# A change to a kernel

A Trainium2 kernel in raw Bass. Each change is traced through the code before it is run; then its result is given, and at the end why.

## The inputs

From the reference program:

~~~python
D_MODEL = 1024
BATCH = 1
SEQ = 128
DEPTH = 1
DEC_BATCH = 1
DEC_SEQ = 1024
PAST_LEN = 256
GRID_W = 64
N_RET_HEADS = 4
RET_DK = 256
RET_DV = 256
D_RET = N_RET_HEADS * RET_DV
D_QK = N_RET_HEADS * RET_DK
D_CONV = 1024
CONV_WIDTH = 31
D_FF = 2816
FFN_CONV_WIDTH = 3
CHUNK = 128
ROPE_BASE = 10000.0
EPS = 1e-6
GN_EPS = 1e-5
IN_COLS = 2 * D_QK + 2 * D_RET + 2 * D_CONV + 2 * D_MODEL
kernel_name = 'retention_conformer_convffn_dit_step'
_drawn_inputs = setup_inputs
def setup_inputs(seed: int = 0) -> dict:
    key = jax.random.key(seed)
    ks = jax.random.split(key, 32)
    def nrm(k, shape, scale):
        return jax.random.normal(k, shape, jnp.float32) * scale
    gamma = 1.0 - 2.0 ** (-5.0 - np.arange(N_RET_HEADS))
    base_logit = jnp.asarray(np.log(gamma) - np.log1p(-gamma), dtype=jnp.float32)
    st_shape = (DEC_BATCH, DEPTH, N_RET_HEADS, RET_DK, RET_DV)
    return {
        'x_prompt': nrm(ks[0], (BATCH, SEQ, D_MODEL), 1.0),
        'x_sample': nrm(ks[1], (DEC_BATCH, DEC_SEQ, D_MODEL), 1.0),
        'state_ret_fwd': nrm(ks[2], st_shape, 0.5),
        'state_ret_bwd': nrm(ks[3], st_shape, 0.5),
        'c': nrm(ks[4], (DEC_BATCH, D_MODEL), 1.0),
        'c_ctx': nrm(ks[5], (D_MODEL,), 1.0),
        'norm1_pre': 1.0 + nrm(ks[6], (DEPTH, D_MODEL), 0.1),
        'norm1_post': 1.0 + nrm(ks[7], (DEPTH, D_MODEL), 0.1),
        'norm2_pre': 1.0 + nrm(ks[8], (DEPTH, D_MODEL), 0.1),
        'norm2_post': 1.0 + nrm(ks[9], (DEPTH, D_MODEL), 0.1),
        'ada_w': nrm(ks[10], (DEPTH, D_MODEL, 6 * D_MODEL), D_MODEL ** -0.5),
        'ada_b': nrm(ks[11], (DEPTH, 6 * D_MODEL), 0.02),
        'w_in': nrm(ks[12], (DEPTH, D_MODEL, IN_COLS), D_MODEL ** -0.5),
        'ret_decay_fwd': base_logit[None] + nrm(ks[13], (DEPTH, N_RET_HEADS), 0.1),
        'ret_decay_bwd': base_logit[None] + nrm(ks[14], (DEPTH, N_RET_HEADS), 0.1),
        'ret_gn_w': 1.0 + nrm(ks[15], (DEPTH, D_RET), 0.1),
        'ret_w_out': nrm(ks[16], (DEPTH, D_RET, D_MODEL), D_RET ** -0.5),
        'conv_dw_w': nrm(ks[17], (DEPTH, CONV_WIDTH, D_CONV), CONV_WIDTH ** -0.5),
        'conv_dw_b': nrm(ks[18], (DEPTH, D_CONV), 0.02),
        'conv_ln_w': 1.0 + nrm(ks[19], (DEPTH, D_CONV), 0.1),
        'conv_ln_b': nrm(ks[20], (DEPTH, D_CONV), 0.02),
        'conv_w_out': nrm(ks[21], (DEPTH, D_CONV, D_MODEL), D_CONV ** -0.5),
        'w_mix_out': nrm(ks[22], (DEPTH, D_MODEL, D_MODEL), D_MODEL ** -0.5),
        'ffn_w_up': nrm(ks[23], (DEPTH, D_MODEL, 2 * D_FF), D_MODEL ** -0.5),
        'ffn_dw_w': nrm(ks[24], (DEPTH, FFN_CONV_WIDTH, 2 * D_FF), FFN_CONV_WIDTH ** -0.5),
        'ffn_dw_b': nrm(ks[25], (DEPTH, 2 * D_FF), 0.02),
        'ffn_w_down': nrm(ks[26], (DEPTH, D_FF, D_MODEL), D_FF ** -0.5),
    }
def setup_inputs(seed=0):
    import zlib
    import numpy as np
    out = dict(_drawn_inputs(seed))
    spreads = {}
    factors = {'state_ret_fwd': 27.526,
     'state_ret_bwd': 31.468,
     'conv_dw_b': 6.225,
     'conv_ln_b': 8.0,
     'ffn_dw_b': 5.188}
    for name, (base, spread) in spreads.items():
        noise = np.random.default_rng([zlib.crc32(name.encode()), seed]).standard_normal(out[name].shape)
        drawn = base * np.exp(spread * noise) if base else spread * noise
        out[name] = __import__('jax').numpy.asarray(drawn.astype(out[name].dtype))
    for name, factor in factors.items():
        out[name] = (out[name] * factor).astype(out[name].dtype)
    return out
~~~

## The kernel

This version passes the check below. Parts that the changes do not touch are left out, as marked.

~~~python
from contextlib import ExitStack
import numpy as np
import concourse.bass as bass
from concourse import mybir
P = 128
D = 1024
KT = D // P
LAT, CTX = 1024, 128
T = LAT + CTX
NT = T // P
NL = LAT // P
TG = 384
# ... lines 13 to 18 left out
FF = 2816
FKT = FF // P
# ... lines 21 to 25 left out
HT = T // 2
QT = HT // 2
# ... lines 28 to 51 left out
def build(nc, a, out_xp, out_xs, out_sf, out_sb):
# ... lines 53 to 57 left out
    with ctx:
# ... lines 59 to 70 left out
        mod = sb("mod", [P, 48, 2])
# ... lines 72 to 114 left out
        cs = s1("cs", [P, KT, 2])
# ... lines 116 to 124 left out
        ada_w = s1("ada_w", [P, 2, KT, P])
# ... lines 126 to 209 left out
        after = [Region((wa_at + W_SLOT, wa_at + 3 * W_SLOT)), Region((wa_at + 4 * W_SLOT, wa_at + 7 * W_SLOT)),
                 Region((wb_at, wb_at + 2 * W_SLOT))]
# ... lines 212 to 225 left out
        ps = ctx.enter_context(nc.psum_tensor("ps", [P, 8, 512], F32))
# ... lines 227 to 243 left out
        ada = a["ada_w"][0].rearrange("(k p) n -> p k n", p=P)
# ... lines 245 to 261 left out
        q.ada_used = sem("ada_used")
# ... lines 263 to 268 left out
        q.hT_lo = sem("hT_lo")
# ... lines 270 to 277 left out
        q.adaU_ok = sem("adaU_ok")
# ... lines 279 to 379 left out
        ada_in = [q.ada_in0, q.ada_in1]
# ... lines 381 to 432 left out
        TAP_KINDS = [(0, 0), (0, 1)] + [(1, 0), (1, 1)]
        def c0_no(j, kind):
            return 2 * j + (kind + 1 if j < PLAIN else 2 - kind)
        def tap_no(j, kind):
            return 4 * c0_no(j, kind)
        T_1, T_2, T_3, T_4 = range(4)
        T_DONE = (8, 10, 13, 14)
        T_SPLIT = (T_2, T_3, T_4, T_1)
        N_PASS, N_CH = 3, 3 * FKT
        def d_bank(n):
            return 2 * (n % 4)
        def d_raw_in(c):
            return wl_in[c % 4], wl_base[c % 4] + 16 * (FKT // 2) + 16 * (c // 4 + 1)
        def g_in(c):
            return tile_in[c % 4], tile_base[c % 4] + 16 * (c // 4 + 1)
        D_TAIL = N_CH - 4
        def d_done(c, tt):
            return 3 * c + tt + 1 if c < D_TAIL else 3 * D_TAIL + 4 * tt + (c - D_TAIL) + 1
        def d_free(c):
            return 3 * c + 3
        def e_sum(n):
            p, x = divmod(n, 3)
            return 6 * p + x + 1 if p < 2 else 12 + 2 * x + 1
        def e_rooted(n):
            p, x = divmod(n, 3)
            return 6 * p + 3 + x + 1 if p < 2 else 12 + 2 * x + 2
        def y_no(n):
            return 7 * (FKT - PLAIN) + n + 1
        def op_src(o):
            if o < 4 * PLAIN:
                j, x = divmod(o, 4)
                return j, x, F_raw[2 * (j % 2) + x // 2][:, (x % 2) * 512:(x % 2 + 1) * 512].rearrange("p (k n) -> p k n", k=4)
            j, x = divmod(o - 4 * PLAIN, 7)
            j += PLAIN
            if x in (U_S1, U_S2, U_S3, U_S4):
                return j, x, {U_S1: E1, U_S2: E2, U_S3: E3, U_S4: E1}[x][:, :, :]
            kind, kh = {U_A11: (0, 0), U_A12: (0, 1), U_A22: (1, 1)}[x]
            return j, x, F_raw[2 * (j % 2) + kind][:, kh * 512:(kh + 1) * 512].rearrange("p (k n) -> p k n", k=4)
        W_GATE0, N_STEP = 2, HEADS * NT
        gate_of, n_gate = {}, W_GATE0
        for s_ in [-8, -7, -6, -5, -4, -2, -1] + list(range(N_STEP)):
            gate_of[s_] = n_gate
            n_gate += 1
        GATE_TAIL = list(range(n_gate, 48))
        def piece(s):
            h, j = s // NT + 1, s % NT
            return h * 8 + j if h < HEADS and j < 8 else None
        def fpiece(n):
            h, j = divmod(n, NT)
            return h * 8 + j if 0 <= n < N_STEP and j < 8 else None
        def cross_no(n):
            h, j = divmod(n, NT)
            return h * 8 + j - 1 if 0 <= n < N_STEP and j else None
        def chunk_of(n):
            return (n % NT - 1) % NT
        def crosses(n):
            return sum(cross_no(m) is not None for m in range(n + 1))
        sb_slot = {(0, c): c for c in range(NL)}
        for h_ in range(1, HEADS):
            sb_slot[h_, NL - 1] = 8 if h_ == 1 else sb_slot[h_ - 2, NL - 1]
            for m in range(1, NL):
# ... lines 494 to 499 stand in the diff
                  16: [("eps", 2), ("scale", 1)], 18: [("scale", 2)], 19: [("split", 0)], 21: [("split", 1)], 23: [("split", 2)]}
        LN_ACT = {6: [("square", 0)], 7: [("square", 1)], 9: [("square", 2)], 12: [("root", 0)], 13: [("root", 1)],
                  14: [("silu", 0)], 16: [("root", 2)], 17: [("silu", 1)], 20: [("silu", 2)]}
        LN_POOL = {0: [("mean", 2)], 1: [("square", 0), ("square", 1)], 2: [("square", 2)]}
        LN_SUM_MEAN, LN_SUM_SQ = (1, 2, 3), (4, 5, 6)
        ln_done = {}
        for plan in (LN_DVE, LN_ACT):
            made = [x for e in sorted(plan) for x in plan[e] if x[0] not in ("split", "silu")]
            ln_done.update({x: n + 1 for n, x in enumerate(made)})
        XT_LAST = (16 * 5, 16 * 4)
        MIX_ORDER = [(0, 0), (1, 0), (0, 1), (1, 1)] + [(t, half) for t in range(2, NT) for half in range(2)]
        LO_ON_DVE = (18, 19)
        def mixed(t):
            return MIX_ORDER.index((t, 1)) + 1
        def mix_banks(t):
            return (4, 6) if t % 2 == 0 else (6, 8)
        def turn_banks(t):
            return (2, 4) if t < NT - 1 else (6, 8)
        block = ctx.enter_context(nc.Block())
        @block.sync
        def _(sp):
            r = 0
            for name in ("c", "c_ctx", "norm1_pre", "norm2_pre", "conv_ln_w", "conv_ln_b", "conv_dw_b",
                         "norm1_post", "norm2_post", "ada_b"):
                v = a[name]
                v = (v if len(v.shape) == 1 else v[0]).rearrange("(k p) -> k p", p=P)
                n = v.shape[0]
                if name == "ada_b":
                    assert r == V_ADAB
                sp.dma_start(rows[r:r + n, 0, :], v).then_inc(q.vec_in, 16)
                r += n
            fw = a["ffn_dw_w"][0].rearrange("w (j p) -> (w j) p", p=P)
            fb = a["ffn_dw_b"][0].rearrange("(j p) -> j p", p=P)
            cw = a["conv_dw_w"][0].rearrange("w (k p) -> (w k) p", p=P)
            sp.dma_start(rows[0:88, 1, :], fw[0:88, :]).then_inc(q.vec_in, 16)
            sp.dma_start(rows[0:44, 2, :], fw[88:132, :]).then_inc(q.vec_in, 16)
            sp.dma_start(rows[44:88, 2, :], fb).then_inc(q.vec_in, 16)
            sp.dma_start(rows[0:124, 3, :], cw[0:124, :]).then_inc(q.vec_in, 16)
            sp.dma_start(rows[0:124, 4, :], cw[124:248, :]).then_inc(q.vec_in, 16)
            xs = a["x_sample"][0].rearrange("(t p) d -> p t d", p=P)
            sp.dma_start(x_all[:, 0:NL, :], xs).then_inc(x_in, 16)
            sp.dma_start(x_all[:, NL, :], a["x_prompt"][0]).then_inc(x_in, 16)
            for n in range(8):
                if n >= 2:
                    sp.wait_ge(ada_in[n % 2], 16 * (n // 2))
                sp.dma_start(ada_p[:, n, :, :], ada[:, :, n * 2 * P:(n + 1) * 2 * P]).then_inc(ada_in[n % 2], 16)
            def row_of(c):
                return gain_d[c * KT:(c + 1) * KT, :].rearrange("k p -> (k p)").partition_broadcast(P)
            wr, wc, wx = (a[n][0].rearrange("(k p) n -> p k n", p=P) for n in ("ret_w_out", "conv_w_out", "w_mix_out"))
            def m_chunk(n):
                if n == 0:
                    sp.wait_ge(q.w_lo, 64)
                if n >= 3:
                    sp.wait_ge(q.w_lo, N_L + n - 2)
                dst = W_raw[:, n % 3, :]
                if n < 16:
                    w, m = (wr, n) if n < 8 else (wc, n - 8)
                    sp.dma_start(dst.rearrange("p (k n) -> p k n", k=KT), w[:, :, m * P:(m + 1) * P]).then_inc(wr_in[n % 3], 16)
                else:
                    half, j = (n - 16) // 4, (n - 16) % 4
                    sp.dma_start(dst.rearrange("p (k n) -> p k n", k=2),
                                 wx[:, 2 * j:2 * j + 2, half * 512:(half + 1) * 512]).then_inc(wr_in[n % 3], 16)
            def chunk_load(n):
# ... lines 563 to 566 left out
                if m >= 0 or n % 6 < 2:
                    s, t = ((5, 4)[n % 6], n // 6) if m < 0 else (6 + m // 8, m % 8)
                    col = s * 1024 + t * P
                    sp.dma_start(chunk_raw(n).rearrange("p (k n) -> p k n", k=KT), w_in_p[:, :, col:col + P]).then_inc(done, 16)
# ... lines 571 to 610 left out
            sp.wait_ge(q.ada_used, 48)
# ... lines 612 to 622 left out
            for s in range(-NT, N_STEP):
                b = piece(s)
                if b is not None and b + 3 < 32:
# ... lines 626 to 695 left out
            def raw_load(j):
# ... lines 697 to 700 left out
                for kind in range(2):
                    x = 2 * (j % 2) + kind
                    col = j * P + kind * FF
                    sp.dma_start(F_raw[x][:, :].rearrange("p (k n) -> p k n", k=KT), wu[:, :, col:col + P]).then_inc(wl_in[x], 16)
# ... lines 705 to 711 left out
                    sp.wait_ge(q.w_lo, N_LM + N_OP + c - 3)
                sp.dma_start(F_raw[c % 4][:, :], wd[:, c % FKT, :]).then_inc(wl_in[c % 4], 16)
            def down_g(c):
                p, k = divmod(c, FKT)
                if c == 0:
                    sp.wait_ge(q.f_ps, product_no(FKT - 1, U_S1))
                if p == 0:
                    sp.wait_ge(q.g_st, 16 * (k + 1))
                if c >= 4:
                    sp.wait_ge(q.dg_lo, c - 3)
                sp.dma_start(g_raw[c % 4][:, :], g_d[k, :, p * TG:(p + 1) * TG]).then_inc(tile_in[c % 4], 16)
            for t in range(2, NT - 1):
                xt_load(t)
                if t == 2:
                    sp.wait_ge(q.mt_ev, 16 * NTG)
                    raw_load(0)
                if t == 3:
                    raw_load(1)
            sp.wait_ge(q.t_dve, 5 * (NL - 1) + XN2)
            rows_load(1)
            xt_load(NT - 1)
            for s_, n in ((xt_st[0], 5), (xt_st[1], 4)):
                sp.wait_ge(s_, 16 * n)
            sp.sem_inc(q.mem_free, 1)
            raw_load(2)
            for j in range(FKT - 2):
                g_store(j)
                if j + 3 < FKT:
                    raw_load(j + 3)
            down_raw(0)
            down_raw(1)
            g_store(FKT - 2)
            down_raw(2)
            down_raw(3)
            for c in range(4):
                down_g(c)
            def out_store(t):
                sp.wait_ge(q.e_o, t + 1)
                dst = out_xs[0, t * P:(t + 1) * P, :] if t < NL else out_xp[0]
                sp.dma_start(dst, x2t[:, t, :]).then_inc(q.out_st, 16)
            for c in range(4, N_CH):
                down_raw(c)
                down_g(c)
                p, k = divmod(c, FKT)
                if c == 6:
                    g_store(FKT - 1)
                if c == 7:
                    for cond in range(2):
                        sp.dma_start(g2_row[:, cond, :], row_of(2 + cond)).then_inc(q.row_in, 16)
                if 8 <= c < 8 + NT:
                    t = c - 8
                    if t >= 2:
                        sp.wait_ge(xt_in[t % 2], XT_LAST[t % 2] + 16 * (t // 2))
                    sp.dma_start(x2t[:, t, :], x2_d[t]).then_inc(xt_in[t % 2], 16)
                if p and k in (14, 16, 18):
                    out_store(3 * (p - 1) + (k - 14) // 2)
            for t in range(6, NT):
                out_store(t)
            sp.wait_ge(q.out_st, 16 * NT)
            sp.wait_ge(q.st_fs, 16 * HEADS)
            sp.wait_ge(q.st_bs, 16 * HEADS)
        @block.tensor
# ... lines 774 to 780 stand in the diff
                        pe.wait_ge(ready, k + 1)
# ... lines 782 to 787 stand in the diff
            pe.transpose(ps[:, 7, 0:120], rows[0:120, 0, :], ident[0:120, 0:120]).then_inc(q.vecT, 1)
            pe.transpose(ps[:, 5, 0:88], rows[0:88, 1, :], ident[0:88, 0:88]).then_inc(q.vecT, 1)
            pe.transpose(ps[:, 5, 128:216], rows[0:88, 2, :], ident[0:88, 0:88]).then_inc(q.vecT, 1)
# ... lines 791 to 801 stand in the diff
                    last = mm(ps[0:2, n // 2, (n % 2) * 256:(n % 2 + 1) * 256], cs[:, k, :], ada_p[:, n, k, :], k == 0, k == KT - 1)
            last.then_inc(q.vecT, 1)
            for m in range(16):
                if m == 0:
                    pe.wait_ge(q.vec_ok, 6)
                pe.transpose(ps[:, 6, 2 * m:2 * m + 2], mod_row[0:2, m * P:(m + 1) * P], ident[0:2, 0:2]).then_inc(q.ada_used, 1)
            for k in range(KT):
                if k == 0:
                    pe.wait_ge(q.xn_ok, NT)
                    pe.wait_ge(q.vec_ok, 6)
                if k >= 2:
                    pe.wait_ge(q.hT_f, k - 1)
                for t in range(NT):
                    last = pe.transpose(ps[:, 3 * (k % 2) + t // 4, (t % 4) * P:(t % 4 + 1) * P],
                                        x_all[:, t, k * P:(k + 1) * P], ident[:, :])
# ... lines 817 to 822 stand in the diff
                pe.wait_ge(q.w_lo, n + 1)
                for g in range(NTG):
                    if i:
                        t = 6 + g if e == 0 else 3 + g
                        pe.wait_ge((q.qk_evac, q.vg_evac)[(i - 1) % 2], NT * ((i - 1) // 2) + t + 1)
# ... lines 828 to 840 stand in the diff
                    if t < 6:
                        pe.wait_ge(q.u_evac, 2 * i + 1 + t // 3)
                    else:
                        pe.wait_ge((q.qk_evac, q.vg_evac)[g], NT * h + t - 5)
                    o = ps[:, t % 6, :]
                    for k in range(KT):
                        n = 6 * i + 2 + k // 2
                        if t == 0 and k % 2 == 0:
                            pe.wait_ge(q.w_lo, n + 1)
# ... lines 850 to 856 stand in the diff
                u_tile(i, 1)
                q_half(i)
            def gate_part(x, half):
                m, g = divmod(x, 3)
                slot = chunk_slot(N_S1 + m)
                if half == 0:
                    if g == 0:
                        pe.wait_ge(q.w_lo, N_S1 + m + 1)
                    if x >= 2:
                        pe.wait_ge(q.g_ev, x - 1)
                    else:
                        pe.wait_ge(q.vg_evac, N_STEP)
                tiles = slice(g * TG // P, (g + 1) * TG // P)
                wh, wl = (y[slot].rearrange("p (k n) -> p k n", k=KT) for y in (w_hi, w_lo))
                o = ps[:, x % 2, 0:TG].rearrange("p (t n) -> p t n", n=P)
                for k in range(4 * half, 4 * half + 4):
                    mm(o, wh[:, k, :], A_hi[:, tiles, k, :], k == 0, False)
                    mm(o, wh[:, k, :], A_lo[:, tiles, k, :], False, False)
                    last = mm(o, wl[:, k, :], A_hi[:, tiles, k, :], False, k == KT - 1)
                if half:
                    last.then_inc(q.g_ps, 1)
            def three(o, x_hi, x_lo, y_hi, y_lo, start, stop):
                mm(o, x_hi, y_hi, start, False)
                mm(o, x_hi, y_lo, False, False)
                return mm(o, x_lo, y_hi, False, stop)
            def outer_b(b):
                pe.wait_ge(q.kb_klo, b + 1)
                pe.wait_ge(q.kb_vlo, b + 1)
                if b:
                    pe.wait_ge(q.st_ev, (b - 1) // 8 * 2 + 1)
                    if (b - 1) % 8:
                        pe.wait_ge(q.Sb_ok, (b - 1) // 8 * 7 + (b - 1) % 8)
                for k in range(2):
                    kk = slice(k * P, (k + 1) * P)
                    last = three(ps[:, 7, k * 256:(k + 1) * 256], kb_hi[:, kk], kb_lo[:, kk], vb_hi[:, :], vb_lo[:, :], True, True)
                last.then_inc(q.Pb_ps, 1)
            def outer_f(f):
                h, j = divmod(f, 8)
                pe.wait_ge(q.kf_klo, f + 1)
                pe.wait_ge(q.kf_vlo, f + 1)
                if f == 0:
                    pe.wait_ge(q.gain, 2)
                else:
                    pe.wait_ge(q.st_ev, (f - 1) // 8 * 2 + 2)
                    if (f - 1) % 8:
                        pe.wait_ge(q.Sf_ok, (f - 1) // 8 * 7 + (f - 1) % 8)
                for k in range(2):
                    kk = slice(k * P, (k + 1) * P)
                    last = three(ps[:, 6, k * 256:(k + 1) * 256], kf_hi[:, kk], kf_lo[:, kk], vf_hi[:, :], vf_lo[:, :], True, True)
                last.then_inc(q.Pf_ps, 1)
            def turn(n):
                pe.wait_ge(tile_in[n % 5], 16 * (n // 5 + 1))
                if n:
                    pe.wait_ge(q.T_lo_ok, n)
                for x in range(4):
                    last = pe.transpose(ps[:, 2, x * P:(x + 1) * P], qt[:, n % 5, x // 2, (x % 2) * P:(x % 2 + 1) * P], ident[:, :])
                last.then_inc(q.T_ps, 1)
            def qk_of(x, n):
                return [[x[:, n % 2, (2 * w + k) * P:(2 * w + k + 1) * P] for k in range(2)] for w in range(2)]
            def scores(n):
                (qh, kh), (ql, kl) = qk_of(T_hi, n), qk_of(T_lo, n)
# ... lines 918 to 922 left out
                for k in range(2):
                    o = ps[:, 3, 0:P]
                    mm(o, kh[k], qh[k], k == 0, False)
                    mm(o, kh[k], ql[k], False, False)
                    last = mm(o, kl[k], qh[k], False, k == 1)
                last.then_inc(q.sc_ps, 1)
            def cross(n):
# ... lines 930 to 935 left out
                for k in range(2):
                    o = ps[:, 4, :]
                    mm(o, qh[k], S_hi[:, k, :], k == 0, False)
                    mm(o, qh[k], S_lo[:, k, :], False, False)
                    last = mm(o, ql[k], S_hi[:, k, :], False, k == 1)
                last.then_inc(q.cr_ps, 1)
# ... lines 942 to 948 left out
            def turned(n):
# ... lines 950 to 953 left out
                for k in range(2):
                    last = pe.transpose(ps[:, 3, (1 + k) * P:(2 + k) * P], o_r[:, n % 2, k * P:(k + 1) * P], ident[:, :])
                last.then_inc(q.rT_ps, 1)
# ... lines 957 to 959 left out
            for s in range(-NT, N_STEP):
                if cross_no(s) is not None:
                    cross(s)
                if piece(s) is not None:
# ... lines 964 to 973 left out
                if fpiece(s + 1) is not None:
# ... lines 975 to 994 left out
            def tile(n):
                hi, lo = (r_hi, r_lo) if n < 8 else (c_hi, c_lo)
                pe.wait_ge(q.w_lo, N_L + n + 1)
                wh, wl = (x.rearrange("p (k n) -> p k n", k=KT) for x in mslot(n))
                for g in range(NTG):
# ... lines 1000 to 1004 left out
                    for k in range(KT):
                        if n in (0, 8):
                            pe.wait_ge(q.cr_lo_ok, n // 8 * NTG * KT + g * KT + k + 1)
                        mm(o, wh[:, k, :], hi[:, k, tok], k == 0, False)
                        mm(o, wh[:, k, :], lo[:, k, tok], False, False)
                        last = mm(o, wl[:, k, :], hi[:, k, tok], False, k == KT - 1)
                    last.then_inc(q.mt_ps, 1)
# ... lines 1012 to 1015 left out
            def ln_mean(g):
# ... lines 1017 to 1020 left out
                mm(ps[:, 6, 0:TG], mean_w[:, :], c_sq[:, 0, tok], True, True).then_inc(q.ln_pe, 1)
            def ln_var(g):
# ... lines 1023 to 1026 left out
                mm(ps[:, 7, 0:TG], mean_w[:, :], c_sq[:, 0, tok], True, True).then_inc(q.ln_pe, 1)
            for n in range(16):
                tile(n)
            def h2_turns(t):
# ... lines 1031 to 1034 left out
                for k in range(KT):
                    last = pe.transpose(ps[:, b0 + k // 4, (k % 4) * P:(k % 4 + 1) * P], mo[:, t % 2, k * P:(k + 1) * P], ident[:, :])
                last.then_inc(q.h2_ps, 1)
            for t, half in MIX_ORDER:
# ... lines 1039 to 1041 left out
                for k in range(KT):
# ... lines 1043 to 1047 left out
                    wh, wl = (x.rearrange("p (k n) -> p k n", k=2)[:, k % 2, :] for x in mslot(cn))
                    tok = slice(t * P, (t + 1) * P)
                    mm(o, m_hi[:, k, tok], wh, k == 0, False)
                    mm(o, m_hi[:, k, tok], wl, False, False)
                    last = mm(o, m_lo[:, k, tok], wh, False, k == KT - 1)
                last.then_inc(q.mo_ps, 1)
                if half == 0 and t >= 2:
                    h2_turns(t - 2)
            def plain(j, kind, qt_):
# ... lines 1057 to 1061 left out
                for k in range(KT):
# ... lines 1063 to 1065 left out
                    wh, wl = O_hi[w % 4][:, k % 4, :], O_lo[w % 4][:, k % 4, :]
                    o = ps[:, b, 0:QT]
                    mm(o, wh, B_hi[:, k, tok], k == 0, False)
                    mm(o, wh, B_lo[:, k, tok], False, False)
                    last = mm(o, wl, B_hi[:, k, tok], False, k == KT - 1)
                last.then_inc(q.f_ps, 1)
# ... lines 1072 to 1083 left out
            def product(j, x):
# ... lines 1085 to 1095 left out
                for k in range(4):
                    wh, wl = O_hi[w % 4][:, k, :], O_lo[w % 4][:, k, :]
                    for n, (l, r) in enumerate(((wh, x_hi), (wh, x_lo), (wl, x_hi))):
                        for h in range(2):
                            last = mm(ps[:, b + h, 0:QT], l, r[:, k, h * QT:(h + 1) * QT], k == n == 0, k == 3 and n == 2)
                last.then_inc(q.f_ps, 1)
# ... lines 1102 to 1121 left out
            def down(c, tt):
# ... lines 1123 to 1132 left out
                for half in range(2):
                    col = slice(half * 512, (half + 1) * 512)
                    o = ps[:, d_bank(n) + half, :]
                    mm(o, gh, D_hi[c % 4][:, col], k == 0, False)
                    mm(o, gh, D_lo[c % 4][:, col], False, False)
                    last = mm(o, gl, D_hi[c % 4][:, col], False, k == FKT - 1)
                last.then_inc(q.fd_ps, 1)
            for c in range(D_TAIL):
                for tt in range(3):
                    down(c, tt)
            for tt in range(3):
                for c in range(D_TAIL, N_CH):
                    down(c, tt)
        @block.scalar
        def _(act):
            def copy(dst, src):
                return act.activation(dst, src, ACT.Copy)
            def split_w(n, used=None):
                act.wait_ge(wl_in[chunk_sem(n)], chunk_in(n))
                if used is not None:
                    act.wait_ge(*used)
                copy(w_hi[chunk_slot(n)], chunk_raw(n)).then_inc(q.w_hi, 1)
            act.dma_start(tab[:, :], a["shape_table"]).then_inc(q.tab_in, 16)
            for n, name in enumerate(("ret_decay_fwd", "ret_decay_bwd")):
                act.dma_start(dec[:, n * HEADS:(n + 1) * HEADS], a[name].partition_broadcast(P)).then_inc(q.tab_in, 16)
            act.wait_ge(q.vec_ok, 1)
            act.activation(cs[:, :, :].rearrange("p k c -> p c k"),
                           V0[:, 0:16].rearrange("p (c k) -> p c k", c=2), ACT.Silu).then_inc(q.dk_exp, 1)
            act.wait_ge(q.dk_arg, 1)
            act.activation(lgt[:, 1, :], lgt[:, 0, :], ACT.Exp, scale=-1.0).then_inc(q.dk_exp, 1)
            act.wait_ge(q.dk_arg, 7)
            act.activation(dk_c[:, :, :], dk_a[:, :, :], ACT.Exp).then_inc(q.dk_exp, 1)
            act.wait_ge(q.dk_arg, 8)
            for h in range(HEADS):
                for d in range(2):
                    act.activation(mtmp[:, 2 * h + d, :], tab[:, NPOS + d * P:NPOS + (d + 1) * P], ACT.Exp,
                                   scale=dkt[:, h, 6 + d:7 + d]).then_inc(q.dk_exp, 1)
            for t in range(NT):
                act.wait_ge(x_in, 32)
                if t >= 2:
                    act.wait_ge(q.ssq_ok, t - 1)
                act.activation(hf[:, t % 2, 0:D], x_all[:, t, :], ACT.Square, accum_out=ssq[:, t:t + 1]).then_inc(q.ssq_ok, 1)
            act.wait_ge(q.rstd, 1)
            act.activation(ssq[:, :], rst[:, :], ACT.Sqrt).then_inc(q.rstd, 1)
            act.wait_ge(q.mod_ok, 2)
            for k in range(KT):
                act.wait_ge(q.hT_ps, k + 1)
                if k >= 2:
                    act.wait_ge(q.hT_lo, k - 1)
                b = 3 * (k % 2)
                h_ = hf[:, k % 2, :]
                act.activation(h_[:, 0:LAT].rearrange("p (b n) -> p b n", b=2), ps[:, b:b + 2, :], ACT.Identity,
                               bias=mod[:, SH1 * KT + k, 0:1], scale=hscale[:, k, 0:1])
                act.activation(h_[:, LAT:T], ps[:, b + 2, 0:P], ACT.Identity,
                               bias=mod[:, SH1 * KT + k, 1:2], scale=hscale[:, k, 1:2]).then_inc(q.hT_f, 1)
                if k in (3, 5):
                    split_w((k - 3) // 2)
            for n in range(2, 4):
                split_w(n)
            def ada_load(x):
                act.wait_ge(q.ada_used, 16 + x - 1)
                act.dma_start(ada_w[:, x % 2, :, :], ada[:, :, (16 + x) * P:(17 + x) * P]).then_inc(ada_in[x % 2], 16)
            def rope_load(r):
                act.dma_start(rope[:, r % 3, :, :], a["rope_table"][r % NL].rearrange("p (c n) -> p c n", c=2)).then_inc(rope_in[r % 3], 16)
# ... lines 1197 to 1202 stand in the diff
                if e == 0:
                    if i:
                        act.wait_ge(q.u_ok, i)
# ... lines 1206 to 1224 stand in the diff
                        else:
                            act.wait_ge(q.qk_evac, h * NT + NT)
                        act.dma_start(qkvg_d[h, t, :, 0:512], qk_st[:, t % 3, :]).then_inc(qk_st_s[t % 3], 16)
                        if t < NL and h * NL + t + 3 < HEADS * NL:
                            rope_load(h * NL + t + 3)
                    else:
                        act.wait_ge(q.q_ps, i * NT + t + 1)
                        if h or t >= 3:
                            act.wait_ge(vg_st_s[t % 3], 16 * (3 * h + t // 3))
                        src = ps[:, t % 6, :]
                        copy(vg_st[:, t % 3, 0:256], src[:, 0:256])
                        act.activation(vg_st[:, t % 3, 256:512], src[:, 256:512], ACT.Silu).then_inc(q.vg_evac, 1)
                        if t:
                            vg_store(h, t - 1)
                if g:
# ... lines 1240 to 1245 stand in the diff
            for r in range(3):
                rope_load(r)
            gn_load(0)
            gn_load(1)
            for i in range(KT):
                for e in range(2, 6):
                    if 6 * i + e >= 4:
                        split_w(6 * i + e, (q.q_ps, i * NT) if i else None)
                u_out(i, 0)
                u_out(i, 1)
                for e in range(2):
                    split_w(6 * (i + 1) + e, (q.u_ps, 2 * KT if i == KT - 1 else 2 * i + e + 1))
                q_out(i)
            def split_m(n):
                if n >= 16:
                    act.wait_ge(q.mt_ps, NTG * (14 if n == 16 else 15 if n == 17 else 16))
                elif n >= 3:
                    act.wait_ge(q.mt_ps, NTG * (n - 2))
                act.wait_ge(wr_in[n % 3], 16 * (n // 3 + 1))
                copy(mslot(n)[0], W_raw[:, n % 3, :]).then_inc(q.w_hi, 1)
            def gate_out(x):
                m, g = divmod(x, 3)
                act.wait_ge(q.g_ps, x + 1)
                if x >= 2:
                    act.wait_ge(gate_st[x % 2], 16 * (x // 2))
                copy(gate_sg[:, x % 2, :], ps[:, x % 2, 0:TG]).then_inc(q.g_ev, 1)
                act.wait_ge(q.g_ev, x + 1)
                act.dma_start(gate_d[m // 8, m % 8, :, g * TG:(g + 1) * TG], gate_sg[:, x % 2, :]).then_inc(gate_st[x % 2], 16)
                if g == 2:
                    split_w(N_S1 + m + 3, None) if m + 3 < 16 else split_m(m - 13)
            def key_b(b):
                h = b // 8
                act.wait_ge(kv_in[b % 3], 16 * (b // 3 + 1))
                if b:
                    act.wait_ge(q.Pb_ps, b)
                copy(kb_hi[:, :], kv[:, b % 3, 0, :]).then_inc(q.kb_hi_ok, 1)
                act.activation(vb_hi[:, :], kv[:, b % 3, 1, :], ACT.Copy, scale=dkt[:, h, 3:4]).then_inc(q.kb_hi_ok, 1)
            def key_f(n):
                f, h = fpiece(n), n // NT
                act.wait_ge(tile_in[n % 5], 16 * (n // 5 + 1))
                if f:
                    act.wait_ge(q.Pf_ps, f)
                copy(kf_hi[:, :], qt[:, n % 5, 1, :]).then_inc(q.kf_hi_ok, 1)
                act.activation(vf_hi[:, :], qt[:, n % 5, 2, :], ACT.Copy, scale=dkt[:, h, 2:3]).then_inc(q.kf_hi_ok, 1)
            def state_hi(n):
                x, h, c = cross_no(n), n // NT, n % NT - 1
                if x:
                    act.wait_ge(q.cr_ps, x)
                if c == NL - 1:
                    act.wait_ge(q.s0b_in, 16 * (h + 1))
                else:
                    act.wait_ge(q.Sb_ok, 7 * h + 7 - c)
                copy(S_hi[:, :, 256:512], S_b[:, sb_slot[h, c], :, :]).then_inc(q.S_hi_ok, 1)
                if c == 0:
                    act.wait_ge(q.s0f_in, 16 * (h + 1))
                else:
                    act.wait_ge(q.Sf_ok, 7 * h + c)
                copy(S_hi[:, :, 0:256], S_f[:, c % 2, :, :]).then_inc(q.S_hi_ok, 1)
            def cross_out(n):
                x, h = cross_no(n), n // NT
                act.wait_ge(q.cr_ps, x + 1)
# ... lines 1307 to 1309 left out
            def masked_hi(n):
# ... lines 1311 to 1313 left out
                copy(sm_hi[:, n % 2, :], sm[:, n % 2, :]).then_inc(q.sm_hi_ok, 1)
            def value_hi(n):
# ... lines 1316 to 1318 left out
                copy(v_hi[:, n % 2, :], qt[:, n % 5, 2, :]).then_inc(q.v_hi_ok, 1)
# ... lines 1320 to 1322 left out
            def turn_hi(n):
# ... lines 1324 to 1328 left out
                copy(T_hi[:, n % 2, :], ps[:, 2, :]).then_inc(q.T_hi_ok, 1)
            def rT_out(n):
# ... lines 1331 to 1334 left out
                copy(rT_st[:, p, :, :].rearrange("p k n -> p (k n)"), ps[:, 3, P:3 * P]).then_inc(q.rT_ok, 1)
                act.wait_ge(q.rT_ok, n + 1)
                act.dma_start(rT_d[2 * h:2 * h + 2, :, c * P:(c + 1) * P].rearrange("k p n -> p k n"), rT_st[:, p, :, :]).then_inc(rT_s[p], 16)
            def state_out(h, x, bank, ready, n, evac, st, dst):
                act.wait_ge(ready, n + 1)
                if h:
                    act.wait_ge(st, 16 * h)
                copy(x[:, :, :], ps[:, bank, :].rearrange("p (k e) -> p k e", k=2)).then_inc(q.st_ev, 1)
# ... lines 1343 to 1349 left out
            for s in range(-NT, N_STEP):
                if cross_no(s) is not None:
                    cross_out(s)
                if cross_no(s + 1) is not None:
                    state_hi(s + 1)
                if piece(s) is not None and piece(s) % 8 == 0:
                    state_out(piece(s) // 8, st_b, 7, q.Pb_ps, piece(s), 1, q.st_bs, out_sb)
                if piece(s + 1) is not None:
# ... lines 1358 to 1361 left out
                if s == -4:
                    act.wait_ge(q.gain, 1)
                    copy(gmr[:, :], ps[0:64, 6, 0:P]).then_inc(q.gain, 1)
                if fpiece(s + 1) is not None and fpiece(s + 1) % 8 == 0:
                    state_out(fpiece(s + 1) // 8, st_f, 6, q.Pf_ps, fpiece(s + 1), 2, q.st_fs, out_sf)
                if fpiece(s + 2) is not None:
# ... lines 1368 to 1381 left out
            def hi_part(g, raw, hi, which):
                act.wait_ge(cr_in[g], 16 * (which + 1))
                tok = slice(g * TG, (g + 1) * TG)
                for k in range(KT):
                    copy(hi[:, k, tok], raw[:, k, tok]).then_inc(q.cr_hi_ok, 1)
            def m_part(e):
# ... lines 1388 to 1390 left out
                copy(m_hi[:, n, tok], m_raw[:, n, tok]).then_inc(q.m_hi_ok, 1)
            def op_hi(o):
# ... lines 1393 to 1403 left out
                copy(O_hi[o % 4][:, :, :], src).then_inc(q.w_hi, 1)
# ... lines 1405 to 1411 left out
            def ln_silu(g):
# ... lines 1413 to 1417 left out
                for k in range(KT):
                    act.wait_ge(q.ln_own, KT * g + k + 1)
                    copy(c_hi[:, k, tok], c_raw[:, k, tok]).then_inc(q.cr_hi_ok, 1)
# ... lines 1421 to 1468 left out
            def B_part(t):
                act.wait_ge(q.h2_ps, t + 1)
                b0, b1 = turn_banks(t)
                copy(B_hi[:, :, t * P:(t + 1) * P].rearrange("p (b k) n -> p b k n", b=2),
# ... lines 1473 to 1484 left out
            def evac(j, n):
# ... lines 1486 to 1491 left out
                copy(dst, ps[:, b:b + len(qs), 0:QT]).then_inc(q.f_eva, 1)
            def p1_copy(j):
# ... lines 1494 to 1496 left out
                copy(f_in[0][:, 0:HT].rearrange("p (b n) -> p b n", n=QT), ps[:, b:b + 2, 0:QT]).then_inc(q.f_eva, 1)
# ... lines 1498 to 1512 left out
            def T_hi_part(x):
                act.wait_ge(q.t_ok, T_DONE[x])
                copy(T_hi4[x][:, :, :], T_raw4[x][:, :, :]).then_inc(q.t_hi, 1)
            def down_hi(c):
# ... lines 1517 to 1521 left out
                copy(D_hi[c % 4][:, :], F_raw[c % 4][:, :]).then_inc(q.w_hi, 1)
            def g_hi_part(c):
# ... lines 1524 to 1526 left out
                copy(g_hi[c % 4][:, :], g_raw[c % 4][:, :]).then_inc(q.dg_hi, 1)
# ... lines 1528 to 1606 left out
        def _(pool):
# ... lines 1608 to 1619 left out
            pool.wait_ge(q.hT_lo, KT)
# ... lines 1621 to 1682 left out
            for s in range(-NT, N_STEP):
                if cross_no(s + 1) is not None:
                    state_lo(s + 1)
                if piece(s + 1) is not None:
# ... lines 1687 to 1690 left out
                if fpiece(s + 2) is not None:
# ... lines 1692 to 1755 left out
        def _(dve):
# ... lines 1757 to 1807 left out
            dve.wait_ge(q.ada_used, 16)
            dve.wait_ge(q.vec_ok, 1)
            dve.tensor_tensor(mod[:, 0:16, :], ps[:, 6, 0:32].rearrange("p (k c) -> p k c", c=2), col2(V_ADAB, 16),
                              ALU.add).then_inc(q.mod_ok, 1)
            dve.wait_ge(q.mod_ok, 1)
            dve.scalar_tensor_tensor(out=hscale[:, :, :], in0=mod[:, SC1 * KT:SC1 * KT + KT, :], scalar=1.0,
                                     in1=col2(V_N1PRE, KT), op0=ALU.add, op1=ALU.mult).then_inc(q.mod_ok, 1)
            for k in range(KT):
# ... lines 1816 to 1818 left out
                dve.tensor_tensor(A_lo[:, :, k, :], h_, Fv(A_hi[:, :, k, :]), ALU.subtract).then_inc(q.hT_lo, 1)
# ... lines 1820 to 1867 left out
            dve.wait_ge(q.adaU_ok, 4)
            dve.tensor_tensor(mod[:, 16:48, :], mod[:, 16:48, :], col2(V_ADAB + 16, 32), ALU.add).then_inc(q.mod_ok, 1)
            dve.wait_ge(q.mod_ok, 3)
            for n, (g_, v) in enumerate(((G1, V_N1POST), (G2, V_N2POST))):
                for c in range(2):
                    dve.tensor_tensor(gm1[:, (2 * n + c) * KT:(2 * n + c + 1) * KT], mod[:, g_ * KT:(g_ + 1) * KT, c],
                                      V0[:, v:v + KT], ALU.mult)
            for c in range(2):
                dve.scalar_tensor_tensor(out=gm1[:, (4 + c) * KT:(5 + c) * KT], in0=mod[:, SC2 * KT:(SC2 + 1) * KT, c], scalar=1.0,
                                         in1=V0[:, V_N2PRE:V_N2PRE + KT], op0=ALU.add, op1=ALU.mult)
            for c in range(2):
                ins = dve.tensor_copy(gm1[:, (6 + c) * KT:(7 + c) * KT], mod[:, SH2 * KT:(SH2 + 1) * KT, c])
# ... lines 1880 to 1926 left out
            def whole(n):
                x, p = cross_no(n), n % 2
                dve.wait_ge(q.in_ps, n + 1)
                if x is not None:
# ... lines 1931 to 1954 left out
            for s in range(-NT, N_STEP):
                if cross_no(s) is not None:
                    cross_sum(s)
                if cross_no(s + 1) is not None:
                    state_lo(s + 1)
                if piece(s) is not None and piece(s) % 8:
                    state_b(piece(s))
                if piece(s + 1) is not None:
# ... lines 1963 to 1969 left out
                if f is not None and f % 8:
                    state_f(s + 1)
                if fpiece(s + 2) is not None:
# ... lines 1973 to 2084 left out
            def t_first(h):
                cols = slice(h * QT, (h + 1) * QT)
                part = lambda x, kh, s_: Fv(x[:, 4 * kh:4 * kh + 4, s_ * HT + h * QT:s_ * HT + (h + 1) * QT])
                r1, r2 = R1[:, :, cols], R2[:, :, cols]
                t_op(r1, part(B_hi, 0, 1), part(B_hi, 0, 0), ALU.subtract)
                t_op(r2, part(B_lo, 0, 1), part(B_lo, 0, 0), ALU.subtract)
# ... lines 2091 to 2093 left out
                t_op(r2, part(B_hi, 1, 1), r1, ALU.subtract)
                t_done()
                t_op(r2, r2, part(B_lo, 1, 1), ALU.add)
# ... lines 2097 to 2104 left out
            def side_taps(j, kind, which=(0, 1)):
                n0 = tap_no(j, kind) - 4
                dve.wait_ge(q.fc0, c0_no(j, kind))
                for n in which:
                    w = 2 * n
                    for piece_, (lo, hi) in enumerate(((0, LAT), (LAT, T))):
# ... lines 2111 to 2113 left out
                        col = w * 2 * FKT + kind * FKT + j
                        dve.scalar_tensor_tensor(out=f_cv[kind][:, o[0]:o[1]], in0=f_in[kind][:, x[0]:x[1]], scalar=VF[:, col:col + 1],
# ... lines 2116 to 2225 left out
_INS = ["x_prompt", "x_sample", "state_ret_fwd", "state_ret_bwd", "c", "c_ctx", "norm1_pre", "norm1_post", "norm2_pre",
        "norm2_post", "ada_w", "ada_b", "w_in", "ret_decay_fwd", "ret_decay_bwd", "ret_gn_w", "ret_w_out", "conv_dw_w",
# ... lines 2228 to 2243 left out
~~~

## The check

Each version is built for the chip and then run in the instruction-level simulator with its race detector on. The run must end, and the outputs must be finite and agree with the reference within bounds. A version can fail by a data race, a semaphore race, a deadlock, NaN or inf, wrong values, a read of memory that it has not written, or a refusal by the build. The simulator fills memory that was never written with NaN and refuses most reads of bytes that still belong to an earlier tile. The race detector takes semaphore waits and drains, with what follows from them, as order. Queue order serves between TensorE's matmuls and transposes, except in the row-tile case below; on another engine it does not order a compute instruction's write after an earlier compute instruction's read, whatever the distance. It also counts as data races, when nothing orders them, two engines on one PSUM bank and 32-partition quadrant, reads included; two matmuls from different row tiles of one tiling mode into one bank and quadrant; and two Pool instructions in which different Q7 cores both read or both write the same 16 partitions, the cores being counted from each operand's start partition. A wait on an engine's compute instruction covers its earlier compute instructions. Most reads of SBUF or PSUM bytes last written under another tensor's name are refused, padding included.

## Change 1, to the kernel above

~~~diff
--- before.py
+++ after.py
@@ -494,6 +494,11 @@
                 sb_slot[h_, NL - 1 - m] = sb_slot[h_ - 1, m - 1]
         SQ_1, ROOT_1, SQ_2, ROOT_2 = 1, 2, 3, 4
         VAR_1, MO, X2, VAR_2, XN2 = 1, 2, 3, 4, 5
+        def ada_unit_of(i, part):
+            x = 4 * i + part - 1
+            return x if x >= 0 else None
+        def ada_at(x):
+            return 6 + x // 8 % 2, 2 * (x % 8)
         LN_MEAN, LN_VAR = {5: 0, 6: 1, 8: 2}, {11: 0, 13: 1, 15: 2}
         LN_PE_MEAN, LN_PE_VAR = (1, 2, 3), (4, 5, 6)
         LN_DVE = {6: [("centre", 0)], 7: [("centre", 1)], 9: [("centre", 2)], 12: [("eps", 0)], 13: [("scale", 0)], 14: [("eps", 1)],
@@ -774,7 +779,7 @@
         def _(pe):
             def mm(out, l, r, start, stop):
                 return pe.matmul(out, l, r, start=start, stop=stop)
-            def fm3(out, wh, wl, a_hi, a_lo, ready=None):
+            def fm3(out, wh, wl, a_hi, a_lo, ready=None, between=None):
                 wh, wl = (x.rearrange("p (k n) -> p k n", k=KT) for x in (wh, wl))
                 for k in range(KT):
                     if ready is not None:
@@ -782,6 +787,8 @@
                     mm(out, wh[:, k, :], a_hi(k), k == 0, False)
                     mm(out, wh[:, k, :], a_lo(k), False, False)
                     last = mm(out, wl[:, k, :], a_hi(k), False, k == KT - 1)
+                    if between is not None:
+                        between(k)
                 return last
             pe.wait_ge(q.ident_ok, 3)
             pe.wait_ge(q.vec_in, 16 * 15)
@@ -791,11 +798,15 @@
             pe.transpose(ps[:, 4, 0:124], rows[0:124, 3, :], ident[0:124, 0:124]).then_inc(q.vecT, 1)
             pe.transpose(ps[:, 4, 128:252], rows[0:124, 4, :], ident[0:124, 0:124]).then_inc(q.vecT, 1)
             pe.wait_ge(q.dk_exp, 1)
-            def ada_unit(w, col):
-                for k in range(KT):
-                    last = mm(ps[:, 6, col:col + 2], w[:, k, :], cs[:, k, :], k == 0, k == KT - 1)
-                last.then_inc(q.ada_used, 1)
-                return last
+            def ada_part(x, k):
+                if k == 0:
+                    if x % 8 == 0 and x >= 16:
+                        pe.wait_ge(q.adaU_ok, x // 8 - 1)
+                    pe.wait_ge(ada_in[x % 2], 16 * (4 + x // 2 + 1))
+                b, col = ada_at(x)
+                last = mm(ps[:, b, col:col + 2], ada_w[:, x % 2, k, :], cs[:, k, :], k == 0, k == KT - 1)
+                if k == KT - 1:
+                    last.then_inc(q.ada_used, 1)
             for n in range(8):
                 pe.wait_ge(ada_in[n % 2], 16 * (n // 2 + 1))
                 for k in range(KT):
@@ -817,6 +828,9 @@
                 last.then_inc(q.hT_ps, 1)
             pe.wait_ge(q.hT_f, KT)
             pe.wait_ge(q.mod_ok, 1)
+            def ada_among(x, step, first, every):
+                if x is not None and step % every == first:
+                    ada_part(x, step // every)
             def u_tile(i, e):
                 n = 6 * i + e
                 slot = chunk_slot(n)
@@ -828,13 +842,9 @@
                     tiles = slice(g * TG // P, (g + 1) * TG // P)
                     last = fm3(ps[:, 3 * e + g, 0:TG].rearrange("p (t n) -> p t n", n=P), w_hi[slot], w_lo[slot],
                                lambda k: A_hi[:, tiles, k, :], lambda k: A_lo[:, tiles, k, :],
-                               ready=q.hT_lo if i == e == g == 0 else None)
+                               ready=q.hT_lo if i == e == g == 0 else None,
+                               between=lambda k: ada_among(ada_unit_of(i, e), KT * g + k, 1, 3))
                 last.then_inc(q.u_ps, 1)
-                for x in (4 * i + 2 * e, 4 * i + 2 * e + 1):
-                    if x % 8 == 0 and x:
-                        pe.wait_ge(q.adaU_ok, x // 8)
-                    pe.wait_ge(ada_in[x % 2], 16 * (4 + x // 2 + 1))
-                    ada_unit(ada_w[:, x % 2, :, :], 2 * (x % 8))
             def q_half(i):
                 h, g = divmod(i, 2)
                 for t in range(NT):
@@ -850,7 +860,11 @@
                         wh, wl = (x[chunk_slot(n)].rearrange("p (k n) -> p k n", k=2)[:, k % 2, :] for x in (w_hi, w_lo))
                         mm(o, A_hi[:, t, k, :], wh, k == 0, False)
                         mm(o, A_hi[:, t, k, :], wl, False, False)
+                        if i == KT - 1 and t == 8:
+                            ada_part(31, k)
                         last = mm(o, A_lo[:, t, k, :], wh, False, k == KT - 1)
+                        if t < 8:
+                            ada_among(ada_unit_of(i, 2 + t // 4), t % 4 * KT + k, 1, 4)
                     last.then_inc(q.q_ps, 1)
             for i in range(KT):
                 u_tile(i, 0)
@@ -1197,6 +1211,9 @@
             def gn_load(h):
                 act.dma_start(gn_head[:, h % 2, :], a["ret_gn_w"][0][h * 256:(h + 1) * 256].partition_broadcast(P)).then_inc(gn_in[h % 2], 16)
             v3 = lambda x: x.rearrange("p (b n) -> p b n", b=3)
+            def ada_out(m):
+                act.wait_ge(q.ada_used, 16 + 8 * (m + 1))
+                copy(mod[:, 16 + 8 * m:24 + 8 * m, :].rearrange("p k c -> p (k c)"), ps[:, ada_at(8 * m)[0], 0:16]).then_inc(q.adaU_ok, 1)
             def u_out(i, e):
                 act.wait_ge(q.u_ps, 2 * i + e + 1)
                 src = ps[:, 3 * e:3 * e + 3, 0:TG]
@@ -1206,19 +1223,18 @@
                     act.activation(v3(sig[:, :]), src, ACT.Sigmoid).then_inc(q.u_evac, 1)
                 else:
                     act.activation(v3(u_a[:, :]), src, ACT.Copy).then_inc(q.u_evac, 1)
-                x = 4 * i + 2 * e
-                for y in (x + 2, x + 3):
-                    if y < 32:
-                        ada_load(y)
-                if x % 8 == 6:
-                    act.wait_ge(q.ada_used, 16 + x + 2)
-                    copy(mod[:, 16 + x - 6:16 + x + 2, :].rearrange("p k c -> p (k c)"), ps[:, 6, 0:16]).then_inc(q.adaU_ok, 1)
+                if i or e:
+                    ada_load(4 * i + 1 + e)
+                if e == 0 and i % 2 == 0 and i:
+                    ada_out(i // 2 - 1)
             def vg_store(h, t):
                 act.wait_ge(q.vg_ok, h * NT + t + 1)
                 act.dma_start(qkvg_d[h, t, :, 512:1024], vg_st[:, t % 3, :]).then_inc(vg_st_s[t % 3], 16)
             def q_out(i):
                 h, g = divmod(i, 2)
                 for t in range(NT):
+                    if t == 5:
+                        ada_load(4 * i + 3)
                     if g == 0:
                         if t < NL:
                             act.wait_ge(q.rope_ok, h * NL + t + 1)
@@ -1240,6 +1256,10 @@
                     vg_store(h, NT - 1)
                     if h + 2 < HEADS:
                         gn_load(h + 2)
+                if i + 1 < KT:
+                    ada_load(4 * i + 4)
+                else:
+                    ada_out(3)
             act.wait_ge(q.hT_lo, KT)
             ada_load(0)
             ada_load(1)
~~~

### Trace

1. The hunks in order.
 - Hunk 1 adds `ada_unit_of(i, part)` = 4i+part-1 and `ada_at(x)` = bank 6 or 7, column 2(x%8).
 - Hunk 2 gives `fm3` a `between` callback after each k.
 - Hunk 3 replaces `ada_unit` by `ada_part(x, k)`: one matmul, with waits on `adaU_ok` and `ada_in` at k=0 and an `ada_used` increment at k=7.
 - Hunk 4 adds `ada_among`.
 - Hunk 5 removes the units after each u tile and threads one unit through it.
 - Hunk 6 threads units through `q_half`, and puts unit 31 in tile 8 of i=7.
 - Hunk 7 adds `ada_out(m)` on ScalarE: PSUM bank 6 or 7 to `mod`.
 - Hunk 8 moves the loads and evacuations in `u_out` and adds `ada_load(4i+3)` at t=5 of `q_out`.
 - Hunk 9 adds `ada_load(4i+4)` or `ada_out(3)` at the end of `q_out`.

2. Is every unit computed once, with all eight k? In `u_tile` the step is 8g+k, 0..23. Steps 1, 4, ..., 22 satisfy `step % every == first` with every=3, and step//3 gives 0..7. In `q_half` the step is (t%4)*8+k, 0..31. Steps 1, 5, ..., 29 give step//4 = 0..7.
 Units for i=0: None, 0, 1, 2. For i=3: 11, 12, 13, 14. For i=7: 27, 28, 29, 30, and then `ada_part(31, k)` for k=0..7. Units 0..31 appear once, ascending, each finished before the next starts.

3. Does an interleaved group disturb another's accumulation? The Trainium skill's PSUM page says `first_mm` clears the bits of the whole bank on the written quadrants. The u groups use banks 0..5 (`3 * e + g`), and the q groups use `t % 6`. The units use 6 and 7, with only one group open there. When unit 1 starts in bank 6, unit 0's columns lose bits but keep data, and nothing adds to them again. The start flag falls on k=0 and stop on k=7. This closes.

4. Do the increments still sit on the right matmul? `fm3` returns `last`, its own matmul. `ada_part` has a local `last`, so `q_half`'s `last` is untouched. In tile 8 the unit's matmul comes before `last = mm(o, A_lo...)`. The lambda reads g while g is current. The operands are the old ones (`ada_w` fp32, `cs` fp32, two columns), so their legality is unchanged.

5. `ada_used` counts. The transposes give 16, and unit x brings it to 17+x. `ada_load(x)` waits for 15+x, which is unit x-2 complete, the last reader of slot x%2. `ada_in[x%2]` gets four increments of 16 from the sync queue. Load x brings it to 16*(4+x//2+1), which is exactly the PE wait. Since unit x-2 itself waited for load x-2, two loads never share a semaphore in flight.

6. Which loads are issued, and in what order? At the start 0 and 1. For i=0: 2 in `u_out(0,1)`, 3 at t=5, 4 at the end. For i=3: 13, 14, 15, 16. For i=7: 29, 30, 31, and then no more. All 32 come once, in order.

7. Can ScalarE block on PE, or PE on ScalarE, for ever?
 - `ada_load(4i+1)` after `u_ps` 2i+1 needs unit 4i-1, inside that tile. `ada_load(4i+2)` needs unit 4i, inside `u_tile(i, 1)`, whose `u_ps` has been awaited.
 - `ada_load(4i+3)` at t=5 needs unit 4i+1, inside q tiles 0..3. Those tiles wait for `u_evac` and `w_lo`, and the load of 4i+1 was issued in `u_out(i, 0)`.
 - `ada_load(4i+4)` needs unit 4i+2, in tiles 4..7. Tiles 6 and 7 wait for evacuations 1 and 2 of that half, already made by the end of `q_out`.
 - PE side: unit 4i-1 in `u_tile(i, 0)` uses the load from t=5 of `q_out(i-1)`. Unit 4i uses the load at its end. For i=0, unit 0 uses the load after `hT_lo` reaches 8, which no later PE work gates.
 - Unit 31: its load waits for 46, unit 29, in tiles 0..3 of `q_half(7)`. PE reaches tile 8 when evacuation 3 is there, and ScalarE passes t=5 without needing tile 8. `ada_out(3)` then waits for 48, reached in tile 8. No cycle is seen.

8. Reuse and reading of the two banks. Units 0..7 go to bank 6, 8..15 to 7, 16..23 to 6 and 24..31 to 7. Unit 16 waits `adaU_ok` 1, unit 24 waits 2. `ada_out(0)` runs in `u_out(2,0)` with `ada_used` at 24 (unit 7, in `u_tile(2,0)`). `ada_out(1)` runs in `u_out(4,0)` with 32 and `ada_out(2)` in `u_out(6,0)` with 40.
 PE meets the wait for 1 in `u_tile(4,1)` and for 2 in `u_tile(6,1)`. The second depends on `u_out(4,0)`, long passed. While ScalarE reads bank 6, PE writes bank 7 or banks 0..5, so there is no collision.

9. Is bank 7 free for unit 8? Its earlier content is the vector transpose `ps[:, 7, 0:120]`. PE waited `vec_ok` 6 before the hT turns; the copy out of bank 7 is in left-out lines, but `V0` is consumed by the Silu behind `vec_ok` 1. Bank 6 held the `mod_row` turns, read by the add behind `mod_ok` 1, for which PE waits.

10. Does `outer_b(0)`, which writes bank 7 with no `st_ev` wait, race `ada_out(3)`? It waits `kb_klo` 1 and `kb_vlo` 1. The lo parts need the hi parts of `key_b(0)`, which ScalarE issues after `q_out(7)`, hence after `ada_out(3)`. A wait on an engine's compute instruction covers its earlier compute instructions, so the chain orders them. The instructions making `kb_klo` are left out, but a residue needs its hi part. Bank 6 was emptied by `ada_out(2)` before any `outer_f`.

11. Who reads `mod[:, 16:48]`? `ada_out(m)` writes rows 16+8m..24+8m, 16 values, matching `ps[:, b, 0:16]`. The reader waits `adaU_ok` 4, and the four copies give exactly 4. That VectorE wait stands at the top level after the lines of the projection stage. It is now met only after `q_out(7)`. If work that `q_out(7)` needs stood behind it, there would be a cycle, but what follows is the gain computation and stage-two definitions.

12. The sync queue's `sp.wait_ge(q.ada_used, 48)` is likewise met later, near the end of `q_half(7)` instead of after `u_tile(7,1)`. ScalarE must pass `split_w(48)` and `split_w(49)` before `q_out(7)`, so those chunk loads must precede this wait. The lines issuing them (571 to 610) are left out. They stand between `chunk_load`'s definition and this wait, so the printed order favours loads first. This stays unproved.

13. Lifetimes of `ada_w` and `cs` extend to tile 8 of i=7. The sync queue is guarded by 48, ScalarE's stage two follows `ada_out(3)`, and VectorE waits `adaU_ok` 4. Pool's first stage-two writes are in left-out lines, and nothing printed contradicts them.

14. Weighing: counts, slots, banks and load order all close. The riskiest new access is `ada_out(3)` reading bank 7 before `outer_b(0)`, closed by ScalarE order through `pe.wait_ge(q.kb_klo, b + 1)`. The remaining risk is a deadlock through step 12, then a lifetime race from step 13. Neither follows from a printed line, so the forecast is a pass.

Verdict before the run: it passes the check (chance of passing: 86 in 100).

### Result

The version passed the check.

## Why change 1 passed

A near version failed with a data race:

~~~text
PsumBankConflict: PSUM bank conflict (core 0): Activation READ(ps) and the earlier PE WRITE(ps) both use PSUM bank 6, partitions 0-31, and nothing orders them: the earlier instruction is PE instruction #1030 and engine Activation is only synchronized with PE instructions through #1013.
Prior Instruction I-2309 :  PE Matmult out=[dt.float32@ps_set+3088:[[4096, 128], [1, 2]]] in=[dt.float32@cs_63_set+2:[[16, 128], [1, 2]], dt.float32@ada_w_71_set+128:[[2048, 128], [1, 128]]] start_tensor_calc=False stop_tensor_calc=False tile_size=(128, 128) tile_position=(0, 0) 
[cut]
~~~

From that version to this one:

~~~diff
--- before.py
+++ after.py
@@ -498,6 +498,6 @@
             x = 4 * i + part - 1
             return x if x >= 0 else None
-        def ada_col(x):
-            return 2 * (x % 16)
+        def ada_at(x):
+            return 6 + x // 8 % 2, 2 * (x % 8)
         LN_MEAN, LN_VAR = {5: 0, 6: 1, 8: 2}, {11: 0, 13: 1, 15: 2}
         LN_PE_MEAN, LN_PE_VAR = (1, 2, 3), (4, 5, 6)
@@ -804,6 +804,6 @@
                         pe.wait_ge(q.adaU_ok, x // 8 - 1)
                     pe.wait_ge(ada_in[x % 2], 16 * (4 + x // 2 + 1))
-                col = ada_col(x)
-                last = mm(ps[:, 6, col:col + 2], ada_w[:, x % 2, k, :], cs[:, k, :], k == 0, k == KT - 1)
+                b, col = ada_at(x)
+                last = mm(ps[:, b, col:col + 2], ada_w[:, x % 2, k, :], cs[:, k, :], k == 0, k == KT - 1)
                 if k == KT - 1:
                     last.then_inc(q.ada_used, 1)
@@ -861,9 +861,9 @@
                         mm(o, A_hi[:, t, k, :], wh, k == 0, False)
                         mm(o, A_hi[:, t, k, :], wl, False, False)
+                        if i == KT - 1 and t == 8:
+                            ada_part(31, k)
                         last = mm(o, A_lo[:, t, k, :], wh, False, k == KT - 1)
-                        if k < KT - 1 and t < 8:
+                        if t < 8:
                             ada_among(ada_unit_of(i, 2 + t // 4), t % 4 * KT + k, 1, 4)
-                        if k < KT - 1 and i == KT - 1 and t == 8:
-                            ada_part(31, k)
                     last.then_inc(q.q_ps, 1)
             for i in range(KT):
@@ -1214,6 +1214,5 @@
             def ada_out(m):
                 act.wait_ge(q.ada_used, 16 + 8 * (m + 1))
-                c = ada_col(8 * m)
-                copy(mod[:, 16 + 8 * m:24 + 8 * m, :].rearrange("p k c -> p (k c)"), ps[:, 6, c:c + 16]).then_inc(q.adaU_ok, 1)
+                copy(mod[:, 16 + 8 * m:24 + 8 * m, :].rearrange("p k c -> p (k c)"), ps[:, ada_at(8 * m)[0], 0:16]).then_inc(q.adaU_ok, 1)
             def u_out(i, e):
                 act.wait_ge(q.u_ps, 2 * i + e + 1)
~~~

The easiest place to break was the read of finished units while PE keeps issuing new ones. `ada_out(0)` runs in `u_out(2, 0)` after `ada_used` reaches 24, that is, unit 7 done. Nothing then holds PE back from unit 8 in `u_tile(2, 1)`. The line that keeps this right is `return 6 + x // 8 % 2, 2 * (x % 8)`: units 0 to 7 use bank 6 and 8 to 15 use bank 7. The return to bank 6 at unit 16 waits for `adaU_ok` 1, and unit 24's return to bank 7 waits for 2.

The near version kept all units in bank 6, with columns `2 * (x % 16)`. Its PE write at `ps_set+3088` is 6 × 512 + 16: bank 6, column 16, with `start_tensor_calc=False`. That fits unit 8 after its first k. The Activation READ is likely `ada_out(0)`, whose copy took columns 0 to 15. The columns are disjoint, but the bank is shared, and Activation is synchronized only through #1013 while the write is #1030. The diff also removes a second, unreported fault: the near version's `k < KT - 1` guard on `ada_part(31, k)` skipped k=7, so `ada_used` could never reach 48.

The deciding rule is that two engines must be ordered on one bank and 32-partition quadrant, whatever the columns. The message applies it, and the Trainium skill's PSUM page says such a collision raises an error and gives wrong data on trn2.

The trace in hindsight. The forecast was right. Step 8 decided it: alternate banks, with unit 16 waiting for `adaU_ok` 1 and unit 24 for 2. Recounted, its values 24, 32 and 40 hold.

Step 7 has one slip: "the load of 4i+1 was issued in `u_out(i, 0)`". For i=0 that call loads nothing; load 1 is issued up front by `ada_load(1)`. The argument survives. Step 1 also misnumbers the hunks: the diff has ten, and the `fm3` change spans the second and third, so its hunks 3 to 9 are the fourth to tenth.

Steps 9 to 13 rested partly on left-out lines. Step 10 placed `key_b(0)` after `q_out(7)` unseen, and step 11 guessed at VectorE's work behind its `adaU_ok` wait. The pass settles, for the simulator, the doubts of step 12 (a sync-queue deadlock at `ada_used` 48) and step 13 (reuse of `ada_w` and `cs`). The passing version has neither fault.

To carry over. When small PSUM results are interleaved into a running matmul stream, check each evacuation against the next unit PE may issue by bank and quadrant, not by column; if they share a bank, a wait is needed, otherwise alternate banks and gate the return.
